# Deeper prefetch of activation tiles for the MLA output projection at the end of attention

A Trainium2 kernel in Tile, reviewed for correctness before it was run.

## The reference

~~~python
import jax, jax.numpy as jnp
from jax import lax
import numpy as np
D_MODEL = 1024
BATCH = 1
SEQ = 1024
DEPTH = 2
GRID_W = 64
CTX_LEN = 256
N_MIXERS = 2
EXPAND = 2
D_INNER = EXPAND * D_MODEL
HG_HEAD_DIM = 128
HG_HEADS = D_INNER // HG_HEAD_DIM
HG_CHUNK = 32
N_HG_LAYERS = (DEPTH + 1) // 2
MLA_NOPE_DIM = 128
MLA_ROPE_DIM = 64
MLA_V_DIM = 128
MLA_HEADS = D_INNER // MLA_V_DIM
MLA_Q_RANK = D_MODEL // 4
MLA_KV_RANK = D_MODEL // 8
MLA_SCALE = (MLA_NOPE_DIM + MLA_ROPE_DIM) ** -0.5
N_MLA_LAYERS = DEPTH // 2
ROPE_THETA = 10000.0
ROPE_AXIS_DIM = MLA_ROPE_DIM // 2
Q_BLOCK = 128
NORM_EPS = 1e-6
kernel_name = "hybrid_hgrn2_mla_dit_trunk"
def _rmsnorm(x, g):
    xf = x.astype(jnp.float32)
    y = xf * lax.rsqrt(jnp.mean(xf * xf, axis=-1, keepdims=True) + NORM_EPS)
    return (y * g.astype(jnp.float32)).astype(x.dtype)
def _axial_rope(n_tokens):
    rows = n_tokens // GRID_W
    row = jnp.repeat(jnp.arange(rows, dtype=jnp.float32), GRID_W)
    col = jnp.tile(jnp.arange(GRID_W, dtype=jnp.float32), rows)
    inv = ROPE_THETA ** (-jnp.arange(0, ROPE_AXIS_DIM, 2, dtype=jnp.float32) / ROPE_AXIS_DIM)
    ang = jnp.concatenate([row[:, None] * inv, col[:, None] * inv], axis=-1)
    return jnp.cos(ang), jnp.sin(ang)
def _apply_rope(x, cos, sin):
    half = x.shape[-1] // 2
    x1 = x[..., :half].astype(jnp.float32)
    x2 = x[..., half:].astype(jnp.float32)
    return jnp.concatenate([x1 * cos - x2 * sin, x1 * sin + x2 * cos], axis=-1).astype(x.dtype)
def _hgrn2_scan(q, k, v, log_f, s0):
    B, L, H, _ = q.shape
    DV = v.shape[-1]
    n = L // HG_CHUNK
    def chunks(t):
        return jnp.moveaxis(t.astype(jnp.float32).reshape(B, n, HG_CHUNK, H, t.shape[-1]), 1, 0)
    tri = jnp.tril(jnp.ones((HG_CHUNK, HG_CHUNK), dtype=bool))[None, :, :, None, None]
    def step(S, xs):
        qc, kc, vc, lfc = xs
        b = jnp.cumsum(lfc, axis=1)
        b_last = b[:, -1]
        o_inter = jnp.einsum('bthk,bhkv->bthv', qc * jnp.exp(b), S)
        decay = jnp.exp(jnp.where(tri, b[:, :, None] - b[:, None, :], -jnp.inf))
        scores = jnp.einsum('bthk,btshk,bshk->bhts', qc, decay, kc)
        o_intra = jnp.einsum('bhts,bshv->bthv', scores, vc)
        S_new = jnp.exp(b_last)[..., None] * S + jnp.einsum(
            'bshk,bshv->bhkv', kc * jnp.exp(b_last[:, None] - b), vc)
        return S_new, o_inter + o_intra
    S, o = lax.scan(step, s0, (chunks(q), chunks(k), chunks(v), chunks(log_f)))
    return jnp.moveaxis(o, 0, 1).reshape(B, L, H, DV), S
def _hgrn2_bidir(q, v, gates, init_states):
    (k_f, lf_f), (k_b, lf_b) = gates
    rev = lambda t: jnp.flip(t, axis=1)
    o_f, s_f = _hgrn2_scan(q, k_f, v, lf_f, init_states[0])
    o_b, s_b = _hgrn2_scan(rev(q), rev(k_b), rev(v), rev(lf_b), init_states[1])
    return o_f + rev(o_b), (s_f, s_b)
def _hgrn2_mixer(h_lat, h_ctx, w_in, lb, o_gain, w_out):
    def project(h):
        B, L, _ = h.shape
        heads = lambda t: t.reshape(B, L, HG_HEADS, HG_HEAD_DIM)
        q, i_in, f_fw, f_bw, z = jnp.split(h @ w_in, 5, axis=-1)
        gates = []
        for d, g in enumerate((f_fw, f_bw)):
            lbd = lb[d]
            gf = g.astype(jnp.float32)
            log_f = jnp.logaddexp(jnp.log(lbd), jnp.log1p(-lbd) + jax.nn.log_sigmoid(gf))
            k = (1.0 - lbd) * jax.nn.sigmoid(-gf)
            gates.append((heads(k), heads(log_f)))
        return heads(jax.nn.silu(q)), heads(i_in), gates, z
    def readout(o, z):
        B, L = o.shape[:2]
        o = _rmsnorm(o, o_gain).reshape(B, L, D_INNER).astype(z.dtype)
        return (o * jax.nn.silu(z)) @ w_out
    Bsz = h_lat.shape[0]
    s0 = jnp.zeros((Bsz, HG_HEADS, HG_HEAD_DIM, HG_HEAD_DIM), jnp.float32)
    q_c, v_c, gates_c, z_c = project(h_ctx)
    o_c, ctx_states = _hgrn2_bidir(q_c, v_c, gates_c, (s0, s0))
    q_l, v_l, gates_l, z_l = project(h_lat)
    o_l, _ = _hgrn2_bidir(q_l, v_l, gates_l, ctx_states)
    return readout(o_l, z_l), readout(o_c, z_c)
def _attend(q_nope, q_pe, k_nope, k_pe, v):
    s = (jnp.einsum('bqhd,bkhd->bhqk', q_nope, k_nope, preferred_element_type=jnp.float32)
         + jnp.einsum('bqhr,bkr->bhqk', q_pe, k_pe, preferred_element_type=jnp.float32))
    p = jax.nn.softmax(s * MLA_SCALE, axis=-1)
    return jnp.einsum('bhqk,bkhd->bqhd', p.astype(v.dtype), v)
def _blocked_attend(q_nope, q_pe, k_nope, k_pe, v):
    B, L, H, _ = q_nope.shape
    n = L // Q_BLOCK
    blk = lambda t: jnp.moveaxis(t.reshape(B, n, Q_BLOCK, H, t.shape[-1]), 1, 0)
    o = lax.map(lambda qs: _attend(qs[0], qs[1], k_nope, k_pe, v), (blk(q_nope), blk(q_pe)))
    return jnp.moveaxis(o, 0, 1).reshape(B, L, H, v.shape[-1])
def _mla_mixer(h_lat, h_ctx, w_in, qa_norm, w_qb, kva_norm, w_kvb, w_out, cos, sin, need_ctx):
    splits = [MLA_Q_RANK, MLA_Q_RANK + MLA_KV_RANK, MLA_Q_RANK + MLA_KV_RANK + MLA_ROPE_DIM]
    def queries(q_a):
        B, L, _ = q_a.shape
        q = (_rmsnorm(q_a, qa_norm) @ w_qb).reshape(B, L, MLA_HEADS, MLA_NOPE_DIM + MLA_ROPE_DIM)
        return q[..., :MLA_NOPE_DIM], q[..., MLA_NOPE_DIM:]
    def keys_values(kv_a):
        B, L, _ = kv_a.shape
        kv = (_rmsnorm(kv_a, kva_norm) @ w_kvb).reshape(B, L, MLA_HEADS, MLA_NOPE_DIM + MLA_V_DIM)
        return kv[..., :MLA_NOPE_DIM], kv[..., MLA_NOPE_DIM:]
    def readout(o, z):
        B, L = o.shape[:2]
        return (o.reshape(B, L, D_INNER) * jax.nn.silu(z)) @ w_out
    q_a, kv_a, k_pe, z = jnp.split(h_lat @ w_in, splits, axis=-1)
    q_nope, q_pe = queries(q_a)
    q_pe = _apply_rope(q_pe, cos[None, :, None, :], sin[None, :, None, :])
    k_pe = _apply_rope(k_pe, cos[None], sin[None])
    k_nope, v = keys_values(kv_a)
    if need_ctx:
        qc_a, kvc_a, kc_pe, z_c = jnp.split(h_ctx @ w_in, splits, axis=-1)
    else:
        kvc_a, kc_pe = jnp.split(h_ctx @ w_in[:, splits[0]:splits[2]], [MLA_KV_RANK], axis=-1)
    kc_nope, v_c = keys_values(kvc_a)
    o_lat = _blocked_attend(q_nope, q_pe,
                            jnp.concatenate([kc_nope, k_nope], axis=1),
                            jnp.concatenate([kc_pe, k_pe], axis=1),
                            jnp.concatenate([v_c, v], axis=1))
    y_lat = readout(o_lat, z)
    y_ctx = None
    if need_ctx:
        qc_nope, qc_pe = queries(qc_a)
        y_ctx = readout(_attend(qc_nope, qc_pe, kc_nope, kc_pe, v_c), z_c)
    return y_lat, y_ctx
def setup_inputs(seed: int = 0) -> dict:
    key = jax.random.key(seed)
    ks = jax.random.split(key, 20)
    f32 = jnp.float32
    def w(k, shape, fan_in):
        return jax.random.normal(k, shape, f32) * fan_in ** -0.5
    def gain(k, shape):
        return 1.0 + 0.1 * jax.random.normal(k, shape, f32)
    mla_in = MLA_Q_RANK + MLA_KV_RANK + MLA_ROPE_DIM + D_INNER
    return {
        "x": jax.random.normal(ks[0], (BATCH, SEQ, D_MODEL), f32),
        "c": jax.random.normal(ks[1], (BATCH, D_MODEL), f32),
        "ctx": jax.random.normal(ks[2], (BATCH, CTX_LEN, D_MODEL), f32),
        "c_ctx": jax.random.normal(ks[3], (D_MODEL,), f32),
        "ada_w": w(ks[4], (DEPTH, D_MODEL, 3 * D_MODEL), D_MODEL),
        "ada_b": 0.02 * jax.random.normal(ks[5], (DEPTH, 3 * D_MODEL), f32),
        "norm_pre": gain(ks[6], (DEPTH, D_MODEL)),
        "norm_post": gain(ks[7], (DEPTH, D_MODEL)),
        "hg_w_in": w(ks[8], (N_HG_LAYERS, D_MODEL, 5 * D_INNER), D_MODEL),
        "hg_lb_logits": jax.random.normal(ks[9], (N_HG_LAYERS, 2, D_INNER), f32),
        "hg_o_norm": gain(ks[10], (N_HG_LAYERS, HG_HEAD_DIM)),
        "hg_w_out": w(ks[11], (N_HG_LAYERS, D_INNER, D_MODEL), D_INNER),
        "mla_w_in": w(ks[12], (N_MLA_LAYERS, D_MODEL, mla_in), D_MODEL),
        "mla_qa_norm": gain(ks[13], (N_MLA_LAYERS, MLA_Q_RANK)),
        "mla_w_qb": w(ks[14], (N_MLA_LAYERS, MLA_Q_RANK, MLA_HEADS * (MLA_NOPE_DIM + MLA_ROPE_DIM)), MLA_Q_RANK),
        "mla_kva_norm": gain(ks[15], (N_MLA_LAYERS, MLA_KV_RANK)),
        "mla_w_kvb": w(ks[16], (N_MLA_LAYERS, MLA_KV_RANK, MLA_HEADS * (MLA_NOPE_DIM + MLA_V_DIM)), MLA_KV_RANK),
        "mla_w_out": w(ks[17], (N_MLA_LAYERS, D_INNER, D_MODEL), D_INNER),
    }
def reference(x, c, ctx, c_ctx, ada_w, ada_b, norm_pre, norm_post,
              hg_w_in, hg_lb_logits, hg_o_norm, hg_w_out,
              mla_w_in, mla_qa_norm, mla_w_qb, mla_kva_norm, mla_w_kvb, mla_w_out):
    cos, sin = _axial_rope(x.shape[1])
    p = jax.nn.softmax(hg_lb_logits.astype(jnp.float32), axis=0)
    lower_bounds = jnp.cumsum(p, axis=0) - p[0:1]
    silu_c = jax.nn.silu(c)
    silu_cc = jax.nn.silu(c_ctx)
    x_lat, x_ctx = x, ctx
    for i in range(DEPTH):
        need_ctx = i < DEPTH - 1
        j = i // N_MIXERS
        mod_lat = (silu_c @ ada_w[i] + ada_b[i])[:, None, :]
        mod_ctx = silu_cc @ ada_w[i] + ada_b[i]
        sh_l, sc_l, gt_l = jnp.split(mod_lat, 3, axis=-1)
        sh_c, sc_c, gt_c = jnp.split(mod_ctx, 3, axis=-1)
        h_lat = _rmsnorm(x_lat, norm_pre[i]) * (1.0 + sc_l) + sh_l
        h_ctx = _rmsnorm(x_ctx, norm_pre[i]) * (1.0 + sc_c) + sh_c
        if i % N_MIXERS == 0:
            y_lat, y_ctx = _hgrn2_mixer(h_lat, h_ctx, hg_w_in[j], lower_bounds[j],
                                        hg_o_norm[j], hg_w_out[j])
        else:
            y_lat, y_ctx = _mla_mixer(h_lat, h_ctx, mla_w_in[j], mla_qa_norm[j], mla_w_qb[j],
                                      mla_kva_norm[j], mla_w_kvb[j], mla_w_out[j],
                                      cos, sin, need_ctx)
        x_lat = x_lat + gt_l * _rmsnorm(y_lat, norm_post[i])
        if need_ctx:
            x_ctx = x_ctx + gt_c * _rmsnorm(y_ctx, norm_post[i])
    return x_lat
_drawn_inputs = setup_inputs
def setup_inputs(seed=0):
    import zlib
    import numpy as np
    out = dict(_drawn_inputs(seed))
    spreads = {}
    factors = {'mla_qa_norm': 4.019}
    for name, (base, spread) in spreads.items():
        noise = np.random.default_rng([zlib.crc32(name.encode()), seed]).standard_normal(out[name].shape)
        drawn = base * np.exp(spread * noise) if base else spread * noise
        out[name] = __import__('jax').numpy.asarray(drawn.astype(out[name].dtype))
    for name, factor in factors.items():
        out[name] = (out[name] * factor).astype(out[name].dtype)
    return out
~~~

## The kernel before

This version passed the check below.

Parts that the change does not touch are left out, as marked.

~~~python
from contextlib import ExitStack
from itertools import chain, cycle
import numpy as np
import concourse.bass as bass
import concourse.tile as tile
from concourse import mybir
F32 = mybir.dt.float32
F32R = mybir.dt.float32r
U8 = mybir.dt.uint8
AF = mybir.ActivationFunctionType
ALU = mybir.AluOpType
AX = mybir.AxisListType
PSUM = bass.MemoryType.PSUM
DRAM = bass.MemoryType.DRAM
P = 128
EPS = 1e-6
ROPE = 64
KVR = 128
QR = 256
def v32(ap):
    return ap.bitcast(F32)
def sub(base, off, dims):
# ... lines 23 to 27 left out
class Net:
    def __init__(self, ctx, tc, a, dims):
# ... lines 30 to 34 left out
        self.groups = [
            (g, min(4, self.NT - g)) for g in range(0, self.NT, 4)
        ]
        self.uid = 0
        self.qgs = [(b, min(4, self.NL - b)) for b in range(0, self.NL, 4)]
    def t(self, pool, shape, dt, tag, **kw):
        self.uid += 1
        return pool.tile(shape, dt, tag=tag, name=f"{tag}_{self.uid}", **kw)
# ... lines 43 to 85 left out
    def silu_rows(self, pool, pp):
        nc, t, D, KT = self.nc, self.t, self.D, self.KT
        rows = []
        for s in range(2):
            r = t(pool, [P, D], F32, f"silu{s}")
            for h in range(0, KT, 4):
                n = min(4, KT - h)
                ps = t(pp, [P, 512], F32, "go"[s])
                nc.scalar.copy(r[:, h * P : (h + n) * P], self.spread(ps, self.csil[:, h : h + n, s]))
# ... lines 95 to 171 left out
    def gate_row(self, pp, ptag, out, layer, s):
        KT = self.KT
        for h in range(0, KT, 4):
            n = min(4, KT - h)
            ps = self.t(pp, [P, 512], F32, ptag)
            row = self.spread(ps, self.mod[:, layer, s, 2 * KT + h : 2 * KT + h + n])
# ... lines 178 to 239 left out
    def split_part(self, hi, lo, src, k):
        n = min(self.KT - k, max(1, self.KT // 2))
        sl = slice(k, k + n)
        raw = self.t(self.early, [P, n, P], F32, "wr")
        self.nc.sync.dma_start(raw, src[:, sl])
        self.split(hi[:, sl], lo[:, sl], raw)
    def load_split(self, pool, src, shape, tag, raws=None, eng=None, raw=None):
# ... lines 247 to 252 left out
        for k in range(0, shape[1], step):
            sl = slice(k, min(k + step, shape[1]))
            raw = self.t(raws or self.wpool, [P, sl.stop - k] + shape[2:], F32, "raw")
            nc.sync.dma_start(raw, src[:, sl])
            self.split(hi[:, sl], lo[:, sl], raw, eng=eng)
        return hi, lo
    def gates(self, h, m, ps, G, st, pool):
# ... lines 260 to 270 left out
        else:
            d = m - 1
            T, K = st["T"], st["K"]
# ... lines 274 to 296 left out
    def products(self, pp, st, G, lhs, rhs, lev):
# ... lines 298 to 303 left out
        A = st["A"]
# ... lines 305 to 307 left out
        elif lev >= 5:
            B = 1 << lev
# ... lines 310 to 338 left out
    def levels(self, pool, pp, st, G):
# ... lines 340 to 342 left out
        XK, YK = st["K"][:, 0], st["K"][:, 1]
        XQ, YQ = st["QX"][:], st["QY"][:]
        T = st["T"]
        for lev in range(7):
            B = 1 << lev
            L = G // B
# ... lines 349 to 354 left out
            NK = t(pool, [P, G], F32, "KX") if lev < 6 else st["K"][:, 0]
            NQ = t(pool, [P, G], F32, f"QF{G}" if lev == 6 else "QX")
# ... lines 357 to 384 left out
            T = T2
            XK, XQ = NK[:] if lev < 6 else NK, NQ[:]
        st["KF"], st["KB"], st["QF"], st["QB"], st["T7"] = XK, YK, XQ, YQ, T
    def states(self, pool, pp, st, g, V, US):
        nc, t = self.nc, self.t
        c0, n = g
        NC, NT = self.NC, self.NT
        for c in range(c0, c0 + n, 2):
            m = min(2, c0 + n - c)
            tp = t(pp, [P, 2, 2, P], F32, "tp")
            kt = t(pool, [P, 2, 2, P], F32, "ev")
# ... lines 396 to 416 left out
    def recur(self, sts, US):
        nc = self.nc
        NC, NT = self.NC, self.NT
# ... lines 420 to 473 left out
    def values(self, pool, wpool, pp, hh, hl, h):
        nc, t, KT = self.nc, self.t, self.KT
        w = min(2, self.NH - h)
        kh = max(1, KT // 2)
        wv = [
# ... lines 479 to 482 left out
        for c in range(0, self.NT, 2):
            m = min(2, self.NT - c)
            ps = t(pp, [P, 2, 2, P], F32, "g")
            for j in range(m):
# ... lines 487 to 492 left out
    def hgrn(self, pool, wpool, pp, hh, hl, yT, wq0, ps0, side, late):
        nc, t, KT, a = self.nc, self.t, self.KT, self.a
        for h in range(self.NH):
            wq = wq0 if h == 0 else self.load_qfb(wpool, h)
            sts = []
            for c0, n in self.groups:
                G = n * P
                sl = slice(c0 * P, c0 * P + G)
                st = {}
                for m in range(3):
# ... lines 503 to 508 left out
                    self.gates(h, m, ps, G, st, pool)
                if h == 0 and (c0, n) == self.groups[min(1, len(self.groups) - 1)]:
                    late()
                if h == 0 and ps0:
# ... lines 513 to 517 left out
            V = V2[:, :, h % 2]
            wz = self.load_split(wpool, a["w_qfbz"][h, :, 3], [P, KT, P], "w")
            Z = t(pool, [P, self.NT * P], F32, "Z")
# ... lines 521 to 527 left out
            US = t(pool, [P, 2, self.NT, P], F32, "US")
# ... lines 529 to 534 left out
    def op_load(self, ypool, w, yT, k, tiles, keep=None, raws=None, y=None, raw=None):
        nc, t, D = self.nc, self.t, self.D
        if keep is None:
            W = self.load_split(self.wpool, w[k], [P, 2, D // 2], "w", raws)
        elif k in keep:
            W = keep[k]
        else:
            own = "pool" in keep
            W = keep[k] = self.load_split(
                keep["pool"] if own else self.wpool, w[k], [P, 2, D // 2], f"kw{k}" if own else "w", raws, raw=raw
            )
        y = self.op_y(ypool, yT, k, tiles) if y is None else y
        return [x.rearrange("p a b -> p (a b)") for x in W] + y
    def op_y(self, ypool, yT, k, tiles):
        nc, t = self.nc, self.t
        o, m = tiles[0] * P, len(tiles)
# ... lines 551 to 556 left out
    def op_mm(self, acc, ld, j, k, first=None, last=None, only=(0, 1)):
        wh, wl, hi, lo = ld
        N = min(self.D, 512)
# ... lines 560 to 565 left out
    def op_run(self, groups, load, accs, done):
        NH = self.NH
# ... lines 568 to 570 left out
        for s in range(last):
            q0 = s // NH
            if q0 < len(groups):
                live[s] = load(groups[q0], s % NH)
            for q in range(max(0, q0 - 1), min(len(groups), q0 + 1)):
                g = groups[q]
                for j in reversed(range(len(g))):
# ... lines 578 to 586 left out
    def post_rms(self, pool, pss):
        nc, t = self.nc, self.t
        nb = len(pss)
        N = min(self.D, 512)
# ... lines 591 to 600 left out
    def post_out(self, pool, pss, x, gate, out):
        nc, t = self.nc, self.t
        N = min(self.D, 512)
# ... lines 604 to 612 left out
    def post(self, pool, pss, x, gate):
        nc, t = self.nc, self.t
        N = min(self.D, 512)
# ... lines 616 to 684 left out
    def mla_rope(self, pool, zpool, pp, kp, a, st, qrD):
        nc, t, NL, NH = self.nc, self.t, self.NL, self.NH
        W = NH * ROPE
        N = min(512, W)
# ... lines 689 to 713 left out
    def mla_z(self, pool, wpool, pp, ptag, a, hh, hl, zT):
        nc, t, KT, NC, NL = self.nc, self.t, self.KT, self.NC, self.NL
        lead = min(3, self.NH)
        halves = list(range(0, NL, 4))
        order = [(h, b) for b in halves for h in range(lead)]
        order += [(h, b) for h in range(lead, self.NH) for b in halves]
        wz = {}
        for h, b in order:
            if h not in wz:
                wz[h] = self.load_split(wpool, a["w_z"][h], [P, KT, P], "w")
            wh, wl = wz[h]
            n = min(4, NL - b) * P
            sl = slice((NC + b) * P, (NC + b) * P + n)
            ps = t(pp, [P, 512], F32, ptag)
# ... lines 728 to 734 left out
    def attn_prep(self, pool, pp, a, st, qrD, zT, h, box):
        nc, t, NL = self.nc, self.t, self.NL
        LQ = NL * P
# ... lines 738 to 802 left out
    def attn_scores(self, pool, pp, st, box, h, b, n, cell, late):
        nc, t, NT = self.nc, self.t, self.NT
        mm = nc.tensor.matmul
        N = n * P
# ... lines 807 to 812 left out
        for e in range(nb):
            m = min(2, NT - 2 * e)
            s = t(pp, [P, 512], F32, "s" if e < 4 else "s5")[:, : 2 * N].rearrange("p (a q) -> p a q", a=2)
            for c in range(m):
# ... lines 817 to 895 left out
    def attn_values(self, pool, pp, st, box, h, b, n, u, cell, yT, direct):
        nc, t, NT = self.nc, self.t, self.NT
        N = n * P
# ... lines 899 to 941 left out
    def attend(self, pool, pp, a, st, qrD, zT, yT, box, tail):
        NL, NH = self.NL, self.NH
        self.pv = self.t(pp, [P, 2, 2 * P], F32, "pv")
        units = [(h, b, min(2, NL - b)) for h in range(NH) for b in range(0, NL, 2)]
        nb = -(-self.NT // 2)
        per = -(-NL // 2)
# ... lines 948 to 951 left out
        for u in range(len(units) + 2):
# ... lines 953 to 965 left out
            for e in range(nb):
                if cur:
                    next(cur)
                if e == (min(1, nb - 1) if low else nb - 1):
                    next(preps, None)
            if old:
# ... lines 972 to 979 left out
            for e in range(nb):
                if low:
                    next(low)
                if e == min(2, nb - 1):
                    if cur:
                        next(cur)
                    if not low:
                        next(preps, None)
                    if done and low:
                        self.attn_high(pool, units[u - 1][2], done)
                        self.attn_low(done, 2)
                if e == min(3, nb - 1):
                    if old:
                        next(old)
# ... lines 994 to 1030 left out
VEC = {}
def vec_layout(D, NH):
    KT = D // P
# ... lines 1034 to 1048 left out
def body(tc, a, out, dims):
    D, NH, NC, NL = dims
    NT = NC + NL
    with ExitStack() as ctx:
        net = Net(ctx, tc, a, dims)
        nc, t = net.nc, net.t
        cpool = ctx.enter_context(tc.tile_pool(name="cpool", bufs=1, reuse_waits="tile"))
        dpool = ctx.enter_context(tc.tile_pool(name="dpool", bufs=1, space=DRAM))
# ... lines 1057 to 1061 left out
        net.lD = t(dpool, [NH * -(-NL // 2), 2 * P], F32, "lD")
        yT1 = [t(dpool, [P, NL * P], F32, f"yT1_{h}") for h in range(NH)]
        def load_x(x, tk):
            src = a["ctx"][tk * P : (tk + 1) * P] if tk < NC else a["x"][(tk - NC) * P : (tk - NC + 1) * P]
            nc.sync.dma_start(x, src)
        TP = lambda st_, name, bufs, **kw: st_.enter_context(
            tc.tile_pool(name=name, bufs=bufs, reuse_waits="tile", **kw)
# ... lines 1069 to 1079 left out
        pp = Split(ga, {"g", "lv"}, TP(p2, "hgb", 2, space=PSUM))
        with ExitStack() as c1:
            pool = Bufs(TP(c1, "start", 1), START_BUFS)
            net.early = pool
            net.silu_cols(pool)
            g0, g1, rest = net.groups[0], net.groups[1:2], net.groups[2:]
            AH = min(5, net.KT)
            net.ada_load(pool, 0)
            rows = net.silu_rows(rpool, pp)
            xs = [t(pool, [P, D], F32, "x") for _ in range(g0[1])]
            for j, x in enumerate(xs):
                load_x(x, j)
            net.ada_load(pool, 1)
            net.bounds(pool)
            net.hidden_stats(pool, g0, xs)
            wq0 = [net.pair(wpool, [P, net.KT, P], "w") for m in range(3)]
            def part(i):
                for m, (hi, lo) in enumerate(wq0):
                    net.split_part(hi, lo, a["w_qfbz"][0, :, m], i)
            part(0)
            for k in range(2, AH):
                net.ada_load(pool, k)
            if net.KT > 1:
                part(net.KT // 2)
            ps0 = [[t(pp, [P, 512], F32, tag)[:, : g0[1] * P] for tag in ("g", "g", "o")]]
            xb = []
            for k in range(net.KT):
                if k + AH < net.KT:
                    net.ada_load(pool, k + AH)
                elif k + AH == net.KT:
                    for g in g1:
                        for j in range(g[1]):
                            xb.append(t(pool, [P, D], F32, ("ada", "adap")[j % 2]))
                            load_x(xb[-1], g[0] + j)
                for part in (1, 0):
                    net.ada_first(pool, pp, "lv", rows, part, k)
                net.hidden_k(pool, pp, "tp", 0, g0, xs, hh, hl, k, act=True)
                net.feed(ps0[0], wq0, g0, hh, hl, k)
                if k == max(0, net.KT - 3):
                    for g in g1:
                        net.hidden_stats(pool, g, xb)
            net.load_mask()
            for g in g1:
                ps0.append([t(pp, [P, 512], F32, tag)[:, : g[1] * P] for tag in B_TAGS])
                for k in range(net.KT):
                    net.hidden_k(pool, pp, "tp", 0, g, xb, hh, hl, k)
                    net.feed(ps0[1], wq0, g, hh, hl, k)
        todo = [(0, 2 * net.KT + k, (0, 1)) for k in range(net.KT)]
        todo += [(1, k, (0, 1)) for k in range(2 * net.KT)]
        todo += [(1, 2 * net.KT + k, (1,)) for k in range(net.KT)]
        yctx = ExitStack()
        with ExitStack() as c2:
            pool = Bufs(TP(c2, "hg", 1), HG_BUFS)
            share = -(-len(todo) // max(1, NH - 2))
            gates, rowgen = [], iter(())
            def side(h):
                nonlocal rowgen
                for layer, n, streams in todo[max(0, h - 1) * share : h * share]:
                    net.ada_tile(wpool, "raw", rows, layer, n, streams)
                if gates:
                    next(rowgen, None)
                elif h * share >= len(todo):
                    for layer, part, s in ((0, 2, 0), (0, 2, 1), (1, 0, 0), (1, 0, 1), (1, 1, 0), (1, 1, 1), (1, 2, 1)):
                        net.ada_fix(layer, part, s)
                    rctx.close()
                    gpool = TP(yctx, "gate", 1, side="right")
                    for s in range(2):
                        gates.append(t(gpool, [P, D], F32, f"gate{s}"))
                    rowgen = chain(*(net.gate_row(pp, "tp", gates[s], 0, s) for s in range(2)))
            def late():
                for g in rest:
                    x2 = t(pool, [P, g[1], D], F32, "US")
                    xs = [x2[:, j] for j in range(g[1])]
                    for j, x in enumerate(xs):
                        load_x(x, g[0] + j)
                    net.hidden(pool, pp, "tp", 0, g, xs, hh, hl, "ev", "raw", False, wpool)
            net.hgrn(pool, wpool, pp, hh, hl, yT0, wq0, ps0, side, late)
            for _ in rowgen:
                pass
            opg = [[0, 1]] + [list(range(i, min(i + 3, NT))) for i in range(2, NT, 3)]
            carve = Carve([t(hpool, hshape, F32R, tag) for tag in ("hh", "hl")])
            acc0 = [[t(ga, [P, 512], F32, tag) for _ in range(-(-D // 512))] for tag in ("g", "lv")]
            for k in range(NH):
                ld = net.op_load(carve, a["w_o"], yT0, k, opg[0])
                for j in range(2):
                    net.op_mm(acc0[j], ld, j, k)
        p2.close()
        zctx = ExitStack()
        zpool = TP(zctx, "zpool", 2)
        with ExitStack() as c3:
            pyp = Bufs(TP(c3, "py", 1), PY_BUFS)
            pool = Bufs(TP(c3, "po", 1), PO_BUFS)
            ob = TP(c3, "opb", 2, space=PSUM)
            xs = []
            hid = []
            def settle():
                for g, xs in hid:
                    net.hidden(pool, ga, "g", 1, (g[0], len(g)), xs, hh, hl, act=True)
                hid.clear()
            lead = min(PRE, NH - 3)
            def load(g, k):
                nonlocal hh, hl
                pre = g == opg[1] and k < lead
                if g == opg[1] and k == lead + 2:
                    hh, hl = t(hpool, hshape, F32R, "hh"), t(hpool, hshape, F32R, "hl")
                    settle()
                return net.op_load(carve if pre else pyp, a["w_o"], yT0, k, g, raws=None if pre else pyp)
            def done(tk, pss, g, end):
                x = t(pool, [P, D], F32, "x")
                load_x(x, tk)
                net.post(pool, pss, x, gates[net.stream(tk)])
                if tk >= NC:
                    nc.sync.dma_start(x1[(tk - NC) * P : (tk - NC + 1) * P], x)
                xs.append(x)
                if end:
                    hid.append((g, list(xs)))
                    xs.clear()
                    if g != opg[0]:
                        settle()
            def accs(q, j):
                src, tag = ((ob, "ab"), (ob, "ac"), (ga, "lv"))[j]
                return [t(src, [P, 512], F32, tag) for _ in range(-(-D // 512))]
            for j in range(2):
                done(j, acc0[j], opg[0], j == 1)
            net.op_run(opg[1:], load, accs, done)
            zs = net.mla_z(zpool, wpool, ga, "lv", a, hh, hl, zT)
            for _ in range(Z_FIRST):
                next(zs, None)
        yctx.close()
        octx = ExitStack()
        mo = Bufs(TP(octx, "mo", 1, side="right"), {"pyr": 2, "pyl": 2, "pyh": 2})
        kctx = ExitStack()
        kpool = TP(kctx, "kpool", 1, side="right")
        st = {
            "vh": t(kpool, [P, NT, KVR], F32R, "vh"),
            "vl": t(kpool, [P, NT, KVR], F32R, "vl"),
            "kh": t(kpool, [P, NT * P], F32R, "kh"),
            "kl": t(kpool, [P, NT * P], F32R, "kl"),
            "kr": t(kpool, [P, NT * P], F32R, "kr"),
            "k5": t(kpool, [P, NT * P], F32R, "k5"),
            "qh": t(kpool, [P, 2, NL * P], F32R, "qh"),
            "ql": t(kpool, [P, 2, NL * P], F32R, "ql"),
        }
        nc.vector.memset(v32(st["k5"][64:]), 0.0)
        nc.vector.memset(v32(st["k5"][64:65]), 1.0)
        net.identr = t(kpool, [P, P], F32R, "identr")
        nc.vector.tensor_copy(net.identr, net.ident)
        net.ones = t(kpool, [P, 1], F32, "ones")
        nc.vector.memset(net.ones, 1.0)
        with ExitStack() as c4:
            pool = wp = Bufs(TP(c4, "mi", 1), MI_BUFS)
            pp = Split(ga, {"g"}, TP(c4, "mip", 2, space=PSUM))
            net.rope = t(wp, [P, NL, 3, ROPE // 2], F32, "rope")
            nc.sync.dma_start(net.rope, a["rope"])
            net.mla_in(pool, pp, wp, a, hh, hl, st)
            for _ in range(Z_MID):
                next(zs, None)
            for _ in net.mla_rope(pool, zpool, pp, wp, a, st, qrD):
                next(zs, None)
        actx = ExitStack()
        early = Bufs(TP(actx, "ae", 1, side="right"), AT_BUFS)
        ep = Bufs(TP(actx, "aep", 1, space=PSUM, side="right"), AT_PSUM)
        box = {}
        units = NH * -(-NL // 4) - Z_MID - Z_FIRST - NL * max(1, NH * ROPE // 512)
        for _ in range(max(0, units - Z_LAST)):
            next(zs, None)
        for _ in net.attn_prep(early, ep, a, st, qrD, zT, 0, box):
            pass
        for _ in zs:
            pass
        gctx.close()
        zctx.close()
        hctx.close()
        sctx = ExitStack()
        sp = TP(sctx, "atp", 4, space=PSUM)
        nb = -(-D // 512)
        accs = lambda pool, tag, m: [[t(pool, [P, 512], F32, tag) for _ in range(nb)] for _ in range(m)]
        mg = [[0, 1], [2, 3], [4, 5]] + [[j] for j in range(6, NL)]
        head, keep, early_y, early_w = [], {}, {}, {}
        def lead():
            n = K_LEAD if NH > K_LEAD else NH // 2
            for k in range(min(n, W_LEAD)):
                lo, hi = (t(net.wpool, [P, 2, D // 2], F32R, tag) for tag in ("wl", "wh"))
                raw = t(net.wpool, [P, 2, D // 2], F32, "raw")
                nc.sync.dma_start(raw, a["w_mo"][k])
                yield
                nc.scalar.copy(hi, raw)
                yield
                nc.vector.tensor_tensor(lo, raw, v32(hi), ALU.subtract)
                keep[k] = hi, lo
            yield
            load = lambda k: net.op_load(mo, a["w_mo"], yT1, k, mg[0], keep)
            ld = load(0)
            yield
            head.extend(accs(sp, "s", 2))
            for k in range(n):
                last = ld
                if k + 1 < n:
                    ld = load(k + 1)
                else:
                    early_y[n] = net.op_y(mo, yT1, n, mg[0])
                if k >= n - W_BUFS["raw"]:
                    q = k + W_BUFS["raw"]
                    early_w[q] = t(net.wpool, [P, 2, D // 2], F32, "raw")
                    nc.sync.dma_start(early_w[q], a["w_mo"][q])
                for j in range(2):
                    net.op_mm(head[j], last, j, k, k == 0, False)
                yield
        with ExitStack() as c5:
            pool = Split(early, EARLY, Bufs(TP(c5, "at", 1), AT_BUFS))
            pp = Split(ep, EARLY, sp)
            with tc.manual_schedule(engines=AT_HAND):
                net.attend(pool, pp, a, st, qrD, zT, yT1, box, lead())
        actx.close()
        kctx.close()
        with ExitStack() as c6:
            kw = TP(c6, "kw", 1)
            raws = TP(c6, "raws", RAW_MO)
            ys = Bufs(TP(c6, "ys", 1), YS_BUFS)
            pool = Bufs(TP(c6, "po2", 1), PO_BUFS)
            ob = TP(c6, "ob2", 4, space=PSUM)
            keep["pool"] = kw
            def done(g, gate, acc):
                for tk, pss in zip(g, acc):
                    x = t(raws, [P, D], F32, "raw")
                    nc.sync.dma_start(x, x1[tk * P : (tk + 1) * P])
                    net.post_out(pool, pss, x, gate, out[tk * P : (tk + 1) * P])
            k0 = K_LEAD if NH > K_LEAD else NH // 2
            ks = list(range(k0, NH)) + list(range(k0))
            for i, g in enumerate(mg):
                acc = accs(*((sp, "s") if i % 2 == 0 else (ob, "acc")), len(g)) if i else head
                run = ks if i else ks[: NH - k0]
                lds = []
                for k in run:
                    ld = net.op_load(ys if i else mo, a["w_mo"], yT1, k, g, keep, raws, early_y.pop(k, None), early_w.get(k))
                    if i == len(mg) - 1 and k in run[-3:]:
                        lds.append((ld, k))
                        continue
                    for j in range(len(g)):
                        net.op_mm(acc[j], ld, j, k, i > 0 and k == run[0], k == run[-1])
                with tc.manual_schedule(engines=AT_ORDER):
                    for b in range(len(acc[0])):
                        for ld, k in lds:
                            for j in range(len(g)):
                                net.op_mm(acc[j], ld, j, k, False, k == run[-1], (b,))
                if not i:
                    gate = t(pool, [P, D], F32, "gate")
                    for _ in net.gate_row(ob, "acc", gate, 1, 1):
                        pass
                done(g, gate, acc)
        octx.close()
        sctx.close()
ADA_PE = {(0, 0), (1, 0), (1, 1), (1, 2), (1, 4), (1, 5), (1, 7)}
START_BUFS = {"wr": 3, "ada": 6, "adap": 4, "adaj": 1, "x": 4, "sqj": 1, "h32": 2, "rsq_m": 2, "ss": 2}
PY_BUFS = {"raw": 4, "pyl": 4, "pyh": 4, "pyr": 3}
PO_BUFS = {"x": 5, "h32": 2, "py": 2, "pjunk": 1, "sqj": 1, "rsq_m": 2, "ss": 2, "pss": 2}
PRE = 3
B_TAGS = ("o", "lv")
K_LEAD = 4
W_LEAD = 3
T_STEPS = 2
LEAD_MID = (7, 5, 3, 1, 0)
LEAD_END = (6, 4, 2)
DIRECT = 4
RAW_MO = 4
YS_BUFS = {"pyr": 6, "pyl": 4, "pyh": 4}
W_BUFS = {"wl": 4, "wh": 4, "raw": 2}
MI_BUFS = {"wal": 3, "wah": 3, "t2": 1, "t3": 1, "kn": 2, "rsq_m": 2, "mss": 2, "ku": 1, "kw": 1}
AT_BUFS = {
    "qr": 1, "wk": 2, "qrh0": 2, "qrl0": 2, "qrh1": 2, "qrl1": 2, "p": 7, "ph": 9, "pl": 9,
    "m2": 2, "mf": 2, "mr": 2, "l2": 2, "l": 3, "rc": 3, "wvh": 3, "wvl": 3, "ya": 4, "rb": 2, "oh": 2, "ol": 1,
}
Z_FIRST = 3
Z_MID = 4
Z_LAST = 5
EARLY = {"wk", "qr", "za0", "wv32", "wvh", "wvl", "wqh", "wql", "qrh0", "qrl0", "pt", "pv", "mt", "s5"}
AT_PSUM = {"pt": 1, "pv": 1, "mt": 1, "s5": 1}
G_TAG = "pt"
AT_PRIO = 60
EXP_PRIO = 0
SCALE = float((128 + ROPE) ** -0.5)
AT_ORDER = {mybir.EngineType.PE}
AT_HAND = {mybir.EngineType.PE, mybir.EngineType.DVE, mybir.EngineType.Activation, mybir.EngineType.Pool}
HG_BUFS = {
    "q": 2, "K": 2, "KX": 2, "QX": 3, "QF512": 2, "QY512": 2, "A4": 2, "ev": 2,
    "rsq_m": 2, "oss": 2, "T7": 6, "ss": 1, "V": 1,
}
class Split:
    def __init__(self, first, tags, second):
        self.first, self.tags, self.second = first, tags, second
    def tile(self, shape, dt, tag, name, **kw):
        return (self.first if tag in self.tags else self.second).tile(shape, dt, tag=tag, name=name, **kw)
class Carve:
    def __init__(self, tiles):
        self.free = [x.rearrange("p a b -> p (a b)") for x in tiles]
    def tile(self, shape, dt, tag, name, **kw):
        n = int(np.prod(shape[1:]))
        i = 0 if self.free[0].shape[1] >= n else 1
        x, self.free[i] = self.free[i][:, :n], self.free[i][:, n:]
        return v32(x) if dt == F32 else x
class Bufs:
    def __init__(self, pool, bufs):
        self.pool, self.bufs = pool, bufs
    def tile(self, shape, dt, tag, name, **kw):
        return self.pool.tile(shape, dt, tag=tag, name=name, bufs=self.bufs.get(tag, 1), **kw)
def layouts(x, c, ctx, c_ctx, ada_w, ada_b, norm_pre, norm_post, hg_w_in, hg_lb_logits,
            hg_o_norm, hg_w_out, mla_w_in, mla_qa_norm, mla_w_qb, mla_kva_norm, mla_w_kvb,
            mla_w_out, grid_w=64, theta=10000.0):
    D = x.shape[-1]
    NL, NC = x.shape[1] // P, ctx.shape[1] // P
    KT = D // P
    DI = hg_w_out.shape[1]
    NH = DI // P
    f = np.float32
    cc = np.ascontiguousarray
    vec_layout(D, NH)
    cols = lambda v: np.asarray(v).reshape(-1, P).T
    vec = np.concatenate(
        [cols(v) for v in (ada_b, norm_pre, norm_post, hg_lb_logits[0], hg_o_norm, mla_qa_norm, mla_kva_norm, c_ctx, c)],
        axis=1,
    )
    W5 = hg_w_in[0].reshape(KT, P, 5, NH, P)
    w_qfbz = W5[:, :, [0, 2, 3, 4]].transpose(3, 1, 2, 0, 4)
    w_v = np.zeros((KT, P, -(-NH // 2) * 2, P), f)
    w_v[:, :, :NH] = W5[:, :, 1]
    w_v = w_v.reshape(KT, P, -1, 2 * P).transpose(2, 1, 0, 3)
    wi = mla_w_in[0].reshape(KT, P, -1)
    order = [slice(QR, QR + KVR), slice(QR + KVR, QR + KVR + ROPE), slice(0, QR)]
    w_a = np.concatenate([wi[:, :, o] for o in order], axis=-1).transpose(1, 0, 2)
    w_z = wi[:, :, QR + KVR + ROPE :].reshape(KT, P, NH, P).transpose(2, 1, 0, 3)
    qb = mla_w_qb[0].reshape(2, P, NH, P + ROPE)
    w_rope = qb[..., P:].transpose(1, 0, 2, 3).reshape(P, 2, NH * ROPE)
    w_qn = qb[..., :P].reshape(QR, NH, P).transpose(1, 2, 0)
    kvb = mla_w_kvb[0].reshape(KVR, NH, 2 * P)
    w_abs = np.concatenate(
        [w_qn, kvb[..., :P].transpose(1, 2, 0), kvb[..., P:].transpose(1, 0, 2)], axis=-1
    )
    s = np.arange(P)
    mask = np.zeros((P, 5, P), f)
    mask[:, 0] = s[:, None] // 2 == s[None] // 2
    for l in range(1, 5):
        B = 1 << l
        mask[:, l] = (s[:, None] // (2 * B) == s[None] // (2 * B)) & (s[:, None] // B != s[None] // B)
    n = np.arange(NL * P)
    half = ROPE // 4
    inv = f(theta) ** (-np.arange(0, ROPE // 2, 2, dtype=f) / f(ROPE // 2))
    row, col = (n // grid_w).astype(f), (n % grid_w).astype(f)
    ang = np.concatenate([row[:, None] * inv, col[:, None] * inv], axis=-1).astype(f)
    cos, sin = np.cos(ang).astype(f), np.sin(ang).astype(f)
    rope = np.stack([cos, -sin, sin], 1).reshape(NL, P, 3, ROPE // 2).transpose(1, 0, 2, 3)
    ins = dict(
        x=x[0], c=np.asarray(c).reshape(-1), ctx=ctx[0], c_ctx=c_ctx, ada_wT=ada_w.transpose(0, 2, 1),
        ada_nat=ada_w[0][:, : 2 * D].reshape(KT, P, 2, KT, P).transpose(2, 3, 1, 0, 4), vec=vec,
        ident=np.eye(P, dtype=f), mask=mask, rope=rope, w_qfbz=w_qfbz, w_v=w_v,
        w_o=hg_w_out[0].reshape(NH, P, 2, D // 2), w_a=w_a, w_z=w_z, w_rope=w_rope, w_abs=w_abs,
        w_mo=mla_w_out[0].reshape(NH, P, 2, D // 2),
    )
    return {k: cc(v) for k, v in ins.items()}, (D, NH, NC, NL)
def kernel(**inputs):
    import concourse.bacc as bacc
    from concourse.bass_utils import run_bass_kernel_spmd
    ins, dims = layouts(**{k: np.asarray(v) for k, v in inputs.items()})
    nc = bacc.Bacc("TRN2", target_bir_lowering=False, num_devices=1, dynamic_dma_scratch_size=1024)
    a = {
        k: nc.dram_tensor(f"in_{k}", v.shape, mybir.dt.from_np(v.dtype), kind="ExternalInput").ap()
        for k, v in ins.items()
    }
    D, NH, NC, NL = dims
    out = nc.dram_tensor("out", (NL * P, D), F32, kind="ExternalOutput").ap()
    with tile.TileContext(nc, schedule_with_timeline_sim=True) as tc:
        body(tc, a, out, dims)
    r = run_bass_kernel_spmd(nc, [{f"in_{k}": v for k, v in ins.items()}], core_ids=[0])
    return r.results[0]["out"].reshape(1, NL * P, D)
~~~

## The change

The lead-in of the last output projection runs inside the attention phase: it accumulates heads 0 to 3 into `head` while attention drains, then the projection block continues from head 4. The change loads and splits the activations of heads 4, 5 and 6 in the last lead step, where before only head 4 was prepared. The projection block pops these prepared pairs from `early_y`, so its first matmuls should not wait for the DMA and the hi/lo split. `Y_LEAD` sets the depth.

~~~diff
--- before.py
+++ after.py
@@ -1276,9 +1276,10 @@
                 last = ld
                 if k + 1 < n:
                     ld = load(k + 1)
                 else:
-                    early_y[n] = net.op_y(mo, yT1, n, mg[0])
+                    for q in range(n, min(NH, n + Y_LEAD)):
+                        early_y[q] = net.op_y(mo, yT1, q, mg[0])
                 if k >= n - W_BUFS["raw"]:
                     q = k + W_BUFS["raw"]
                     early_w[q] = t(net.wpool, [P, 2, D // 2], F32, "raw")
                     nc.sync.dma_start(early_w[q], a["w_mo"][q])
@@ -1336,8 +1337,9 @@
 PRE = 3
 B_TAGS = ("o", "lv")
 K_LEAD = 4
 W_LEAD = 3
+Y_LEAD = 3
 T_STEPS = 2
 LEAD_MID = (7, 5, 3, 1, 0)
 LEAD_END = (6, 4, 2)
 DIRECT = 4
~~~

## The check

The check is the build for the chip, then a run in the instruction-level simulator with its race detector on. The run must end, and the outputs must be finite and agree with the reference within bounds. The ways it can end:

A. it passes
B. a data race: two accesses to the same memory (SBUF, PSUM or DRAM) that nothing orders, a PSUM bank conflict among them
C. a semaphore race: a wait that different increments can meet, or an increment or clear that is not ordered with a wait and can change what the wait sees
D. deadlock or hang: instructions wait on each other for ever, whether the build finds the cycle, the simulator stops, or the run times out
E. NaN or inf turns up in an output or on the way
F. wrong values: finite, but they differ from the reference by more than the check allows
G. a read of memory that was never written or still holds another tile's data, or an access out of bounds
H. the build refuses the kernel: no space, an operand or instruction that the hardware rules do not allow, or a check of the builder such as low-precision accumulation
I. the chip stops the program with an error

## The review, before the run

**Trip count.** With D_INNER = 2048, NH = 16. `n = K_LEAD = 4`, so the `else` branch runs once, at k = 3. `range(n, min(NH, n + Y_LEAD))` gives q = 4, 5, 6. The consumer runs `ks[:NH - k0]` = 4..15 with `early_y.pop(k, None)`, so all three entries are used once, for the same group `mg[0]`. Indices and shapes are right.

**Data readiness.** `op_y` reads `yT1[4..6]`, tiles 0 and 1. The lead runs at the tail of attention, because `head` takes the four `sp` "s" banks. Those heads were stored long before, and Tile tracks the DRAM tiles. No race is visible.

**Weights.** `early_w` is unchanged: q = 4 and 5, two "raw" tiles for `W_BUFS["raw"]` = 2. Safe.

**PSUM.** The `head` groups still open at k = 0 and close at `k == run[-1]`. Matmul order and flags are untouched, so the numerics are the same.

**Slots of `mo`: the doubtful place.** The pool is `{"pyr": 2, "pyl": 2, "pyh": 2}`, side right, opened before attention and unchanged by the diff. The body of `op_y` is not shown. The tags imply a raw tile `pyr` and the split pair `pyh`/`pyl`. The pair lives until the matmuls of its head.

Calling the two slots A and B, first writes come in code order:
- y0→A and y1→B.
- y2→A after mm(0), and y3→B after mm(1).
- y4→A after mm(2). This was the old end of the sequence, and it fits exactly.
- y5→B needs mm(3). Those matmuls are written after the `op_y` calls in the same step. They are on PE and need only y3 and W3, which were written in the previous step. PE can reach them while the split engine waits, so this resolves.
- y6→A needs the release of y4. The readers of y4 are the matmuls of k = 4, which exist only in the c6 block, after attention.

`pyr` itself is not the trouble: raw6 needs only the split of raw4.

**Engine order.** The lead runs inside `tc.manual_schedule(engines=AT_HAND)`, which lists PE, DVE, Activation and Pool. The split of y6 therefore holds a fixed place in its engines' order and cannot be deferred past later hand-ordered work. If attention has DVE or Activation work after that step (last normalisation), that work sits behind y6.

The matmuls of k = 4 need the split of W4 into `kw`. That pool opens only after c5, `actx` and `kctx` close, so its space probably overlaps tiles that the rest of attention still holds. This gives a cycle: y6 split → release of y4 → mm(4) → W4 split into `kw` → end of attention → DVE/Activation work queued behind y6.

Even if y6 is the last item in hand order, W4's split would have to overtake it on the same engines. Ordinary Tile scheduling can do that, but whether it may cross a hand-ordered block is not shown. This is the one route to a pass: y6 waits, W4 is split, mm(4) frees A.

The old code needed only y4, whose release condition mm(2) was already behind it in program order. The new depth needs three live pairs plus y3, against two slots.

**Space.** No tile sizes or buffer counts change, so an SBUF overflow is unlikely. Because slots are granted only after release, reading another tile's bytes is also unlikely.

**Least trust:** `early_y[q] = net.op_y(mo, yT1, q, mg[0])` at q = 6, against `"pyl": 2, "pyh": 2`.

A 30%, B 1%, C 1%, D 63%, E 0.5%, F 1%, G 1.5%, H 1.5%, I 0.5%

Forecast: D

## The result

The version deadlocked.

~~~text
DeadlockException: Deadlock detected!
Tile raw_6454_33068 (needed by I-33069, InstDMACopy from kernel.py::256) is waiting for a slot of tag 'raw' of pool 'raws' (bufs=4); all of that tag's slots are held by raw_6433_32978, raw_6436_32996, raw_6442_33020, raw_6448_33044.
Tile pyr_6445_33026 (needed by I-33027, InstDMACopy from kernel.py::554) is waiting for a slot of tag 'pyr' of pool 'mo' (bufs=2); all of that tag's slots are held by pyr_6424_32901, pyr_6439_33002.
Tile pyh_6423_32900 (needed by I-32903, InstTensorCopy from kernel.py::188) is waiting for a slot of tag 'pyh' of pool 'mo' (bufs=2); all of that tag's slots are held by pyh_6417_32888, pyh_6420_32894.
Tile pyh_6522_33341 (needed by I-33344, InstTensorCopy from kernel.py::188) is waiting for a slot of tag 'pyh' of pool 'ys' (bufs=4); all of that tag's slots are held by pyh_6510_33269, pyh_6513_33287, pyh_6516_33305, pyh_6519_33323.
Tile pyr_6541_33450 (needed by I-33451, InstDMACopy from kernel.py::554) is waiting for a slot of tag 'pyr' of pool 'ys' (bufs=6); all of that tag's slots are held by pyr_6523_33342, pyr_6526_33360, pyr_6529_33378, pyr_6532_33396, pyr_6535_33414, pyr_6538_33432.
If the tiles on a line above must be live at the same time, raise bufs= for their tag or give some of them another tag.
  line 1451, in kernel: with tile.TileContext(nc, schedule_with_timeline_sim=True) as tc:
~~~

## The repair

A later version passed the same check. Against the failing version:

~~~diff
--- before.py
+++ after.py
@@ -1271,26 +1271,27 @@
             load = lambda k: net.op_load(mo, a["w_mo"], yT1, k, mg[0], keep)
             ld = load(0)
             yield
             head.extend(accs(sp, "s", 2))
             for k in range(n):
                 last = ld
                 if k + 1 < n:
                     ld = load(k + 1)
                 else:
-                    for q in range(n, min(NH, n + Y_LEAD)):
-                        early_y[q] = net.op_y(mo, yT1, q, mg[0])
+                    early_y[n] = net.op_y(mo, yT1, n, mg[0])
                 if k >= n - W_BUFS["raw"]:
                     q = k + W_BUFS["raw"]
                     early_w[q] = t(net.wpool, [P, 2, D // 2], F32, "raw")
                     nc.sync.dma_start(early_w[q], a["w_mo"][q])
                 for j in range(2):
                     net.op_mm(head[j], last, j, k, k == 0, False)
+                if k + 1 == n:
+                    early_y[n + 1] = net.op_y(mo, yT1, n + 1, mg[0])
                 yield
         with ExitStack() as c5:
             pool = Split(early, EARLY, Bufs(TP(c5, "at", 1), AT_BUFS))
             pp = Split(ep, EARLY, sp)
             with tc.manual_schedule(engines=AT_HAND):
                 net.attend(pool, pp, a, st, qrD, zT, yT1, box, lead())
         actx.close()
         kctx.close()
         with ExitStack() as c6:
@@ -1332,19 +1333,18 @@
         sctx.close()
 ADA_PE = {(0, 0), (1, 0), (1, 1), (1, 2), (1, 4), (1, 5), (1, 7)}
 START_BUFS = {"wr": 3, "ada": 6, "adap": 4, "adaj": 1, "x": 4, "sqj": 1, "h32": 2, "rsq_m": 2, "ss": 2}
 PY_BUFS = {"raw": 4, "pyl": 4, "pyh": 4, "pyr": 3}
 PO_BUFS = {"x": 5, "h32": 2, "py": 2, "pjunk": 1, "sqj": 1, "rsq_m": 2, "ss": 2, "pss": 2}
 PRE = 3
 B_TAGS = ("o", "lv")
 K_LEAD = 4
 W_LEAD = 3
-Y_LEAD = 3
 T_STEPS = 2
 LEAD_MID = (7, 5, 3, 1, 0)
 LEAD_END = (6, 4, 2)
 DIRECT = 4
 RAW_MO = 4
 YS_BUFS = {"pyr": 6, "pyl": 4, "pyh": 4}
 W_BUFS = {"wl": 4, "wh": 4, "raw": 2}
 MI_BUFS = {"wal": 3, "wah": 3, "t2": 1, "t3": 1, "kn": 2, "rsq_m": 2, "mss": 2, "ku": 1, "kw": 1}
 AT_BUFS = {
~~~

## Which parts matter

Each of these was run through the same check:

- only the part of the repair at lines 1280 to 1281 (from `for q in range(n, min(NH, n + Y_LEAD)):`) of the failing version: passed the check
- only the part of the repair at lines 1288 to 1288 (from `yield`) of the failing version: deadlocked, as before

## Why

**The fault.** The lines at fault are `for q in range(n, min(NH, n + Y_LEAD)):` and `early_y[q] = net.op_y(mo, yT1, q, mg[0])`. With `n` = 4 and `Y_LEAD` = 3 they prepare heads 4, 5 and 6. They do so in a pool that still has `{"pyr": 2, "pyl": 2, "pyh": 2}`.

**Counting the tiles.** The names carry `uid`, which rises by one per tile. `pyh_6417`, `pyh_6420` and `pyh_6423` are three apart. That fits three `op_y` calls in a row, each making a raw tile, a high part and a low part. They are heads 4, 5 and 6.

From `raw_6436` on, the `raws` names step by six: three tiles for the weights and three for the activations. From `raw_6433` to `raw_6436` the step is three, as for head 6, whose activations come from `early_y`. So those raws are the weights of heads 6, 7, 8 and 9, and the waiting `raw_6454` is head 10. `pyr_6439` is head 7 and `pyr_6445` is head 8.

**Order of events, in code order.**
1. Head 4's pair takes the slot that head 2 frees.
2. Head 5's pair takes head 3's slot. The message shows `pyh_6420` holding it, so the matmuls of k = 3 did release head 3.
3. Head 6's raw, `pyr_6424`, is loaded. Its split needs a slot for `pyh_6423`, which `pyh_6417` and `pyh_6420` hold.
4. The readers of head 4's pair are the `op_mm` calls for k = 4. They stand in the `c6` block, after attention. Head 5's readers come later still.

So the waiter, the split of head 6, stands inside the attention block, and what frees its slot stands after that block. `attend` runs under `tc.manual_schedule(engines=AT_HAND)`, which names PE, DVE, Activation and Pool.

**The other lines follow.** `pyr_6445` waits because `pyr_6424` is unsplit and `pyr_6439` comes behind it in the same tags. The four `raws` tiles are loaded weights whose readers have not released them. The `ys` lines belong to work after the first token group, since `op_load` is given `ys` when `i` is not 0. Four `ys` high parts wait for their matmuls, and six raws queue behind them.

**The repair.** Run alone, the part that puts back `early_y[n] = net.op_y(mo, yT1, n, mg[0])` passed. It takes out the calls for heads 5 and 6, which is the code before the change apart from the unused constant, so the third live pair is gone and the cause is cured. The added `early_y[n + 1]` call, with the loop left in, deadlocked as before, so it is no part of the cure. Together with the first part it passed, and it keeps a prefetch of two pairs, which is what two slots hold. Removing `Y_LEAD` only clears an unused constant.

`Y_LEAD = 2` with the loop kept, or three buffers each for `pyh` and `pyl`, would also fit the count. Both are not run, and the second needs SBUF space that no listing shows.

**Not settled.** The message lists slot waits only, so it does not show what kept the k = 4 matmuls from running. One candidate is remaining attention work held behind head 6's split in hand order, with the matmuls after it on PE. Another is that the weight splits into `kw` wait for space that attention tiles still occupy. Held `raws` tiles beside completed `ys` splits fit the second, but do not prove it. The `ys` splits also show that some work written after the block was scheduled although head 6's split was not.

## On a chip

The build stopped with `DeadlockException`, so there was no program for a chip to run. If the same order and the same two slots were forced by hand-written waits, the result would be an unsatisfiable set of waits, which the Trainium skill's page "Debugging Trainium Hangs" lists among the usual causes of a hang; this was not run.

## The review in hindsight

The forecast was right. The step that decided it was the walk through slots A and B, ending in "y6→A needs the release of y4", with the remark that those readers "exist only in the c6 block, after attention". The message confirms it: `pyh_6423` waits while `pyh_6417` and `pyh_6420` hold. It also confirms that `pyr` was "not the trouble" at first, since `pyr_6424` got its slot.

One sentence overstates the count: "three live pairs plus y3, against two slots". The review itself had found that the k = 3 matmuls free head 3, and `pyh_6420` took that slot. The shortage is three pairs against two slots.

The cycle it drew through `kw` and the hand-ordered engines is plausible, but the message does not prove each edge.

## What to carry to other kernels

When a prefetch grows deeper, count the pairs that are live together against `bufs`, tag by tag, and for each one beyond the count find the line whose reader frees a slot. If that reader stands after the hand-scheduled block that contains the waiting write, as here, suspect a deadlock. In the message, look first for the waiter whose holders' readers come later in code order; full queues in other pools may only be its consequence. Here two prefetched pairs in two slots passed and three did not.
